# A change to a kernel

A Trainium2 kernel in Tile. Each change is traced through the code before it is run; then its result is given, and at the end why.

## The inputs

From the reference program:

~~~python
D_MODEL = 1024
BATCH = 1
SEQ = 256
DEPTH = 1
MEM_LEN = 256
MEM_HEADS = 4
MEM_HEAD_DIM = D_MODEL // MEM_HEADS
A_HEADS = 8
A_HEAD_DIM = 64
A_WIDTH = A_HEADS * A_HEAD_DIM
MOBA_BLOCK = 256
MOBA_TOPK = 3
B_HEADS = 4
B_QK_DIM = 64
B_V_DIM = 2 * B_QK_DIM
B_QK_WIDTH = B_HEADS * 2 * B_QK_DIM
B_WIDTH = B_HEADS * B_V_DIM
MIX_WIDTH = A_WIDTH + B_WIDTH
IN_WIDTH = 3 * A_WIDTH + 2 * B_QK_WIDTH + B_WIDTH
IN_SPLITS = [A_WIDTH, 2 * A_WIDTH, 3 * A_WIDTH, 3 * A_WIDTH + B_QK_WIDTH, 3 * A_WIDTH + 2 * B_QK_WIDTH]
N_ATT_HEADS = A_HEADS + B_HEADS
REL_BUCKETS = 32
REL_MAX_DIST = 128
D_FF = -(-8 * D_MODEL // (3 * 256)) * 256
Q_BLOCK = 128
EPS = 1e-6
NEG_INF = -1e30
kernel_name = "hybrid_moba_diffattn_parallel_heads"
_drawn_inputs = setup_inputs
def setup_inputs(seed: int = 0) -> dict:
    key = jax.random.key(seed)
    ks = jax.random.split(key, 24)
    f32 = jnp.float32
    def w(k, shape, fan_in):
        return jax.random.normal(k, shape, f32) * (fan_in ** -0.5)
    def gain(k, shape):
        return 1.0 + 0.02 * jax.random.normal(k, shape, f32)
    return {
        "x": jax.random.normal(ks[0], (BATCH, SEQ, D_MODEL), f32),
        "mem": jax.random.normal(ks[1], (BATCH, MEM_LEN, D_MODEL), f32),
        "mix_norm_g": gain(ks[2], (DEPTH, D_MODEL)),
        "w_in": w(ks[3], (DEPTH, D_MODEL, IN_WIDTH), D_MODEL),
        "moba_out_g": gain(ks[4], (DEPTH, A_WIDTH)),
        "diff_lambda": 0.1 * jax.random.normal(ks[5], (DEPTH, 4, B_QK_DIM), f32),
        "diff_subln_g": gain(ks[6], (DEPTH, B_V_DIM)),
        "w_out": w(ks[7], (DEPTH, MIX_WIDTH, D_MODEL), MIX_WIDTH),
        "rel_bias_table": 0.5 * jax.random.normal(ks[8], (REL_BUCKETS, N_ATT_HEADS), f32),
        "cross_norm_g": gain(ks[9], (DEPTH, D_MODEL)),
        "mem_norm_g": gain(ks[10], (DEPTH, D_MODEL)),
        "w_cq": w(ks[11], (DEPTH, D_MODEL, MEM_HEADS * MEM_HEAD_DIM), D_MODEL),
        "w_ck": w(ks[12], (DEPTH, D_MODEL, MEM_HEADS * MEM_HEAD_DIM), D_MODEL),
        "w_cv": w(ks[13], (DEPTH, D_MODEL, MEM_HEADS * MEM_HEAD_DIM), D_MODEL),
        "w_co": w(ks[14], (DEPTH, MEM_HEADS * MEM_HEAD_DIM, D_MODEL), MEM_HEADS * MEM_HEAD_DIM),
        "ffn_norm_g": gain(ks[15], (DEPTH, D_MODEL)),
        "w_gate": w(ks[16], (DEPTH, D_MODEL, D_FF), D_MODEL),
        "w_up": w(ks[17], (DEPTH, D_MODEL, D_FF), D_MODEL),
        "w_down": w(ks[18], (DEPTH, D_FF, D_MODEL), D_FF),
        "final_norm_g": gain(ks[19], (D_MODEL,)),
    }
def setup_inputs(seed=0):
    import zlib
    import numpy as np
    out = dict(_drawn_inputs(seed))
    spreads = {}
    factors = {'moba_out_g': 5.146,
     'diff_subln_g': 5.799,
     'cross_norm_g': 8.0,
     'mem_norm_g': 8.0,
     'ffn_norm_g': 4.955,
     'final_norm_g': 2.853}
    for name, (base, spread) in spreads.items():
        noise = np.random.default_rng([zlib.crc32(name.encode()), seed]).standard_normal(out[name].shape)
        drawn = base * np.exp(spread * noise) if base else spread * noise
        out[name] = __import__('jax').numpy.asarray(drawn.astype(out[name].dtype))
    for name, factor in factors.items():
        out[name] = (out[name] * factor).astype(out[name].dtype)
    return out
~~~

## The kernel

This version passes the check below. Lines that stand in the diff are not repeated here, as marked.

~~~python
import math
from contextlib import ExitStack
import numpy as np
import concourse.bass as bass
import concourse.tile as tile
from concourse import mybir
from concourse.masks import make_identity
from concourse._compat import with_exitstack
FT = mybir.dt.float32
FR = mybir.dt.float32r
AF = mybir.ActivationFunctionType
OP = mybir.AluOpType
AX = mybir.AxisListType
P = 128
D = 1024
S = 256
KT = D // P
FF = 2816
NFF = FF // P
EPS = 1e-6
NEG = -1e30
LAMBDA_INIT = 0.8 - 0.6 * math.exp(0.0)
def rel_buckets():
    n = np.arange(S)
    big = np.maximum(n, 16).astype(np.float32) / np.float32(16)
    large = 16 + (np.log(big) / np.float32(math.log(128 / 16)) * np.float32(16)).astype(np.int32)
    return np.where(n < 16, n, np.minimum(large, 31))
@with_exitstack
def layer(ctx: ExitStack, tc: tile.TileContext, x, mem, mix_norm_g, w_in, moba_out_g, diff_lambda,
          diff_subln_g, w_out, rel_bias_table, cross_norm_g, mem_norm_g, w_cq, w_ck, w_cv, w_co,
          ffn_norm_g, w_gate, w_up, w_down, final_norm_g, out):
    nc = tc.nc
    ctx.enter_context(tc.manual_schedule())
    const = ctx.enter_context(tc.tile_pool(name="const", bufs=1))
    slots = ctx.enter_context(tc.tile_pool(name="slots", bufs=1))
    wpool = ctx.enter_context(tc.tile_pool(name="wpool", bufs=3))
    small = ctx.enter_context(tc.tile_pool(name="small", bufs=3))
    dram = ctx.enter_context(tc.tile_pool(name="dram", bufs=1, space=bass.MemoryType.DRAM))
    ps = ctx.enter_context(tc.tile_pool(name="ps", bufs=1, space=bass.MemoryType.PSUM))
    def slot(i, dt=FR):
        return slots.tile([P, KT, S], dt, name=f"b{i}", tag=f"b{i}")
    def acc(name="acc"):
        return ps.tile([P, 2, 256], FT, name=name, tag="acc", bufs=3)
    def att(name="att"):
        return ps.tile([P, 2, 256], FT, name=name, tag="att", bufs=3)
    def obank(name="ob"):
        return ps.tile([P, 512], FT, name=name, tag="ob", bufs=2)
    chunks = []
    def cols(w, c):
        return w[0, :, c * 256:(c + 1) * 256].rearrange("(k p) c -> p k c", p=P), (KT, 256)
    def rows(w, r, c, nk, nc_):
        return (w[0, r * P:(r + nk) * P, c * nc_:(c + 1) * nc_].rearrange("(k p) c -> p k c", p=P),
                (nk, nc_))
    for base in (0, 6):
        qk = [cols(w_in, base + i) for i in range(4)]
        chunks += [qk[0], qk[2], qk[1], qk[3]]
# ... lines 57 to 70 stand in the diff
            return
        state["dma"] = i + 1
        src, (a, b) = chunks[i]
        t = wpool.tile([P, a, b], FT, name="wr", tag="wr")
        n = a // parts
# ... lines 76 to 139 stand in the diff
    bias = mx.tile([P, 12, 256], FT, name="bias")
    sd = strip_d[:, :, :]
    for q in range(P // NR):
# ... lines 143 to 156 stand in the diff
        r = const.tile([P, n], FT, name=name)
# ... lines 158 to 164 stand in the diff
            nc.tensor.matmul(pr[:, 0, t * P:(t + 1) * P], ones, dg, start=True, stop=True)
        R = const.tile([P, 1, 256], FT, name=name)
        nc.scalar.activation(R[:, 0, :], pr[:, 0, :], AF.Copy)
        return R
    def transposed(src, j, bank):
# ... lines 170 to 177 stand in the diff
            nc.scalar.activation(dH[:, k, :], srcs[:, a, :], AF.Copy, scale=g(gi + k))
            nc.vector.scalar_tensor_tensor(dL[:, k, :], srcs[:, a, :], g(gi + k), dH[:, k, :],
                                           op0=OP.mult, op1=OP.subtract)
# ... lines 181 to 266 stand in the diff
            nc.vector.tensor_tensor_reduce(out=e[:, cs], in0=b[:, cs], in1=bias[:, bh, (1 - t) * P:256],
                                           op0=OP.add, op1=OP.min, scale=-1.0, scalar=3e38,
                                           accum_out=nm[:, t:t + 1])
        for t in range(2):
            cs = slice(t * P, t * P + (t + 1) * P)
# ... lines 272 to 291 stand in the diff
            cs = slice(t * P, t * P + (t + 1) * P)
# ... lines 293 to 364 stand in the diff
            for t in range(2):
                nc.tensor.transpose(bank[:, a, t * P:(t + 1) * P],
                                    on[:, e // 4, t, (e % 4) * P:(e % 4 + 1) * P], ident)
        for a in range(2):
            e = 2 * e2 + a
            gi = g(G_MOBA + e) if e < 4 else g(G_SUB)
# ... lines 371 to 430 stand in the diff
            xs = xT[:, 2 * i:2 * i + 2, :]
            nc.vector.tensor_tensor(xs, o, xs, op=OP.add)
            split_g(dH, dL, i, xs, gi)
# ... lines 434 to 446 stand in the diff
                                 start=a == 0, stop=a == 1)
# ... lines 448 to 469 stand in the diff
            n = 0
            for kt in (2 * hd, 2 * hd + 1):
                for a, k in ((q2[0], KH), (q2[1], KH), (q2[0], KL)):
                    nc.tensor.matmul(b[:, t, :], a[:, kt, t * P:(t + 1) * P], k[:, kt, :],
                                     start=n == 0, stop=n == 5)
                    n += 1
# ... lines 476 to 482 stand in the diff
        rc = small.tile([P, 2], FT, name="rc", tag="rc", bufs=4)
        nc.vector.reciprocal(rc, lc[:, hd, :])
# ... lines 485 to 594 stand in the diff
_OUTS = [((1, 256, 1024), 'float32')]
def kernel(**inputs):
    import numpy as _np
    import concourse.bacc as _bacc
    import concourse.tile as _tile
    from concourse import mybir as _mybir
    from concourse.bass_utils import run_bass_kernel_spmd as _run
    nc = _bacc.Bacc("TRN2", target_bir_lowering=False, num_devices=1)
    arrays, args = {}, []
    for name in _INS:
        a = _np.ascontiguousarray(inputs[name])
        arrays[f"in_{name}_dram"] = a
        args.append(nc.dram_tensor(f"in_{name}_dram", a.shape, _mybir.dt.from_np(a.dtype),
                                   kind="ExternalInput").ap())
    for i, (shape, dtype) in enumerate(_OUTS):
        dt = _mybir.dt.from_np(_np.dtype(dtype))
        args.append(nc.dram_tensor(f"out_{i}_dram", shape, dt, kind="ExternalOutput").ap())
    with _tile.TileContext(nc) as tc:
        layer(tc, *args)
    r = _run(nc, [arrays], core_ids=[0])
    return r.results[0]["out_0_dram"]
~~~

## The check

Each version is built for the chip and then run in the instruction-level simulator with its race detector on. The run must end, and the outputs must be finite and agree with the reference within bounds. A version can fail by a data race, a semaphore race, a deadlock, NaN or inf, wrong values, a read of memory that it has not written, or a refusal by the build. The simulator fills memory that was never written with NaN and refuses most reads of bytes that still belong to an earlier tile. Tile gives a tile its slot at its first write; tiles of one tag take their slots in the order in which the code first writes them, while other ready work may be reordered; a deadlock over slots is found when the kernel is built.

## Change 1, to the kernel above

~~~diff
--- before.py
+++ after.py
@@ -57,14 +57,17 @@
         v0 = 2 if base == 0 else 5
         chunks += [rows(w_in, 0, v0, 4, 512), rows(w_in, 4, v0, 4, 512)]
     chunks += [cols(w_ck, i) for i in range(4)]
-    chunks += [rows(w_cv, 4 * k, c, 4, 512) for c in range(2) for k in range(2)]
-    for w in (w_out, w_cq, w_co):
+    chunks += [rows(w_cv, 4 * k, 0, 4, 512) for k in range(2)]
+    for w in (w_out, w_cq):
         chunks += [cols(w, i) for i in range(4)]
+    chunks += [rows(w_cv, 4 * k, 1, 4, 512) for k in range(2)]
+    chunks += [cols(w_co, i) for i in range(4)]
     for j in range(NFF // 2):
         chunks += [cols(w_gate, j), cols(w_up, j)]
     chunks += [rows(w_down, 2 * j, 0, 2, 1024) for j in range(NFF // 2)]
+    NP = 4
     raws, ready = {}, {}
-    state = {"dma": 0, "split": 0, "use": 0}
+    state = {"dma": 0, "part": 0, "use": 0, "slot": 0, "credit": 0.0}
     def wdma(parts=1):
         i = state["dma"]
         if i >= len(chunks):
@@ -76,64 +79,96 @@
         for q in range(parts):
             nc.sync.dma_start(t[:, q * n:(q + 1) * n, :], src[:, q * n:(q + 1) * n, :])
         raws[i] = t
-    def wsplit(parts=2):
-        i = state["split"]
+    def wpart():
+        i, q = divmod(state["part"], NP)
         if i >= len(chunks):
             return
-        state["split"] = i + 1
-        _, (a, b) = chunks[i]
-        t = raws.pop(i)
-        h = wpool.tile([P, a, b], FR, name="wh", tag="wh")
-        l = wpool.tile([P, a, b], FR, name="wl", tag="wl")
-        n = a // parts
-        for q in range(parts):
-            s = slice(q * n, (q + 1) * n)
-            nc.scalar.activation(h[:, s, :], t[:, s, :], AF.Copy)
-            nc.vector.tensor_tensor(l[:, s, :], t[:, s, :], h[:, s, :], op=OP.subtract)
-        ready[i] = (h, l)
-        wdma()
+        state["part"] += 1
+        a, b = chunks[i][1]
+        if q == 0:
+            ready[i] = (wpool.tile([P, a, b], FR, name="wh", tag="wh"),
+                        wpool.tile([P, a, b], FR, name="wl", tag="wl"))
+        n = a * b // NP
+        t, h, l = (v.rearrange("p a b -> p (a b)")[:, q * n:(q + 1) * n] for v in (raws[i], *ready[i]))
+        nc.scalar.activation(h, t, AF.Copy)
+        nc.vector.tensor_tensor(l, t, h, op=OP.subtract)
+        if q == NP - 1:
+            raws.pop(i)
+            wdma()
+    todo = {}
+    def at(slot, fn, *args):
+        todo.setdefault(max(slot, state["slot"] + 1), []).append((fn, args))
+    def later(n, fn, *args):
+        at(state["slot"] + n, fn, *args)
+    def tick():
+        state["slot"] += 1
+        for fn, args in todo.pop(state["slot"], ()):
+            fn(*args)
+        use = state["use"]
+        lead = state["part"] - NP * use
+        state["credit"] += 1.0 if use == 1 else 0.5 if lead >= 6 else 0.75
+        while state["credit"] >= 1.0:
+            state["credit"] -= 1.0
+            if state["part"] < NP * (use + 2):
+                wpart()
     def wuse():
         i = state["use"]
         state["use"] = i + 1
-        while state["split"] < min(i + 3, len(chunks)):
-            wsplit()
+        while state["part"] < NP * (i + 1):
+            wpart()
         return ready.pop(i)
+    def run(steps):
+        for fn, args in steps:
+            fn(*args)
+            tick()
+    gvA = const.tile([8, P], FT, name="gvA")
+    nc.scalar.dma_start(gvA, mix_norm_g[0].rearrange("(k p) -> k p", p=P))
     xn = slot(0, FT)
-    for t in range(2):
-        nc.sync.dma_start(xn[:, 4 * t:4 * t + 4, :].rearrange("p a b -> p (a b)"),
-                          x[0, t * P:(t + 1) * P, :])
-    wdma(4)
+    xv = xn.rearrange("p a b -> p (a b)").rearrange("p (t c) -> p t c", t=2)
+    xsrc = x[0].rearrange("(t p) c -> p t c", p=P)
+    nc.sync.dma_start(xv[:, :, 0:512], xsrc[:, :, 0:512])
+    src, (wa_, wb_) = chunks[0]
+    w0 = wpool.tile([P, wa_, wb_], FT, name="wr", tag="wr")
+    nc.sync.dma_start(w0[:, 0:2], src[:, 0:2])
+    nc.sync.dma_start(w0[:, 2:4], src[:, 2:4])
+    nc.sync.dma_start(xv[:, :, 512:1024], xsrc[:, :, 512:1024])
+    nc.sync.dma_start(w0[:, 4:8], src[:, 4:8])
+    raws[0] = w0
+    state["dma"] = 1
     wdma(2)
+    wdma()
     memn = slot(3, FT)
+    warm = const.tile([P, 1], FT, name="warm")
+    nc.vector.memset(warm, 0.0)
+    nc.scalar.activation(warm, warm, AF.Exp)
     ident = const.tile([P, P], FT, name="ident")
     make_identity(nc, ident)
     ones = const.tile([P, P], FT, name="ones")
     nc.gpsimd.memset(ones, 1.0)
     mhalf = const.tile([P, 8], FT, name="mhalf")
     nc.gpsimd.memset(mhalf, -0.5)
-    gv = const.tile([37, P], FT, name="gv")
-    r = 0
-    for g in (mix_norm_g, cross_norm_g, mem_norm_g, ffn_norm_g, moba_out_g, diff_subln_g):
-        n = g.shape[1] // P
-        nc.scalar.dma_start(gv[r:r + n, :], g[0].rearrange("(k p) -> k p", p=P))
-        r += n
     tT = const.tile([12, 32], FT, name="tT")
     nc.gpsimd.dma_start(tT, rel_bias_table.rearrange("b h -> h b"))
+    gvB = const.tile([29, P], FT, name="gvB")
+    r = 0
+    for g in (cross_norm_g, mem_norm_g, ffn_norm_g, moba_out_g, diff_subln_g):
+        n = g.shape[1] // P
+        nc.scalar.dma_start(gvB[r:r + n, :], g[0].rearrange("(k p) -> k p", p=P))
+        r += n
     lp = const.tile([P, 4, 64], FT, name="lp")
     nc.gpsimd.dma_start(lp.rearrange("p a b -> p (a b)"),
                         bass.AP(tensor=diff_lambda.tensor, offset=diff_lambda.offset,
                                 ap=[[0, P], [1, 256]]))
     mixer = ExitStack()
     mx = mixer.enter_context(tc.tile_pool(name="mixer", bufs=1))
-    sq = const.tile([P, D], FT, name="sq")
-    strip = sq[0:12, 0:384]
-    nc.vector.memset(strip, NEG)
+    strip = mx.tile([12, 384], FT, name="strip")
+    nc.gpsimd.memset(strip, NEG)
     bk = rel_buckets()
     for b in range(32):
         d = np.nonzero(bk == b)[0]
         if len(d):
             lo, hi = 255 - int(d[-1]), 255 - int(d[0]) + 1
-            nc.vector.tensor_copy(strip[:, lo:hi], tT[:, b:b + 1].to_broadcast([12, hi - lo]))
+            nc.gpsimd.tensor_copy(strip[:, lo:hi], tT[:, b:b + 1].to_broadcast([12, hi - lo]))
     NR = 32
     strip_d = dram.tile([NR, 12, 384], FT, name="strip_d")
     nc.gpsimd.dma_start(strip_d.rearrange("r h c -> h r c"), strip[:, None, :].to_broadcast([12, NR, 384]))
@@ -143,14 +178,18 @@
         nc.gpsimd.dma_start(bias[q * NR:(q + 1) * NR], bass.AP(
             tensor=sd.tensor, offset=sd.offset + 127 - q * NR,
             ap=[[12 * 384 - 1, NR], [384, 12], [1, 256]]))
-    gp = att("gp")
-    nc.tensor.transpose(gp[:, 0, 0:37], gv, ident[:37, :37])
+    sq = const.tile([P, D], FT, name="sq")
     gT = const.tile([P, 37], FT, name="gT")
-    nc.vector.tensor_copy(gT, gp[:, 0, 0:37])
-    nc.vector.tensor_scalar(gT[:, 36:37], gT[:, 36:37], 1.0 - LAMBDA_INIT, None, op0=OP.mult)
     G_MIX, G_CROSS, G_MEM, G_FFN, G_MOBA, G_SUB = 0, 8, 16, 24, 32, 36
     def g(i):
         return gT[:, i:i + 1]
+    def load_g(gv, r, n):
+        gp = acc("gp")
+        nc.tensor.transpose(gp[:, 0, 0:n], gv, ident[:n, :n])
+        nc.vector.tensor_copy(gT[:, r:r + n], gp[:, 0, 0:n])
+    def load_g_rest():
+        load_g(gvB, 8, 29)
+        nc.vector.tensor_scalar(gT[:, 36:37], gT[:, 36:37], 1.0 - LAMBDA_INIT, None, op0=OP.mult)
     def rstd(ssum, n, width, name):
         t = small.tile([P, n], FT, name=name + "v", tag=f"rv{n}")
         nc.vector.tensor_scalar(t, ssum, 1.0 / width, EPS, op0=OP.mult, op1=OP.add)
@@ -158,7 +197,7 @@
         nc.gpsimd.tensor_tensor(r, t, mhalf[:, :n], op=OP.pow)
         return r
     def row_bcast(r2, name):
-        pr = att("pr")
+        pr = obank("pr").rearrange("p (a b) -> p a b", a=2)
         for t in range(2):
             dg = small.tile([P, P], FT, name="dg", tag="dg", bufs=2)
             nc.vector.tensor_scalar(dg, ident, r2[:, t:t + 1], None, op0=OP.mult)
@@ -170,8 +209,7 @@
         for a in range(2):
             for t in range(2):
                 nc.tensor.transpose(bank[:, a, t * P:(t + 1) * P],
-                                    src[:, 4 * t:4 * t + 4, :].rearrange("p a b -> p (a b)")
-                                    [:, (2 * j + a) * P:(2 * j + a + 1) * P], ident)
+                                    src[:, t, (2 * j + a) * P:(2 * j + a + 1) * P], ident)
     def split_g(dH, dL, j, srcs, gi):
         for a in range(2):
             k = 2 * j + a
@@ -181,86 +219,86 @@
     def split(dH, dL, src):
         nc.scalar.activation(dH, src, AF.Copy)
         nc.vector.tensor_tensor(dL, src, dH, op=OP.subtract)
-    def ws(o, w, c, a, kts, start=True, stop=True, group=True):
+    def ws(o, w, a, k, first, last):
         (h, l), (aH, aL) = w, a
-        n = len(kts)
-        for i, k in enumerate(kts):
+        for c in range(2):
             cs = slice(c * P, (c + 1) * P)
             for q, (m, b) in enumerate(((h, aH), (h, aL), (l, aH))):
-                nc.tensor.matmul(o, m[:, k, cs], b[:, k, :],
-                                 start=start and i == 0 and q == 0,
-                                 stop=stop and i == n - 1 and q == 2, skip_group_check=not group)
+                nc.tensor.matmul(o[:, c, :], m[:, k, cs], b[:, k, :], start=first and c == 0 and q == 0,
+                                 stop=last and q == 2, skip_group_check=True)
+    def ws_steps(o, w, a, kts=range(KT)):
+        return [(ws, (o, w, a, k, k == 0, k == KT - 1)) for k in kts]
     def as_(o, a, ka, ts, w, kw, cs, start, stop):
         (aH, aL), (h, l) = a, w
         for q, (m, b) in enumerate(((aH, h), (aL, h), (aH, l))):
             nc.tensor.matmul(o, m[:, ka, ts], b[:, kw, cs], start=start and q == 0,
                              stop=stop and q == 2)
+    def flat(t):
+        return t.rearrange("p a b -> p (a b)")
     xT = const.tile([P, KT, S], FT, name="xT")
     hH, hL = slot(1), slot(2)
     h = (hH, hL)
-    for j in range(4):
-        bank = (att if j % 2 else acc)()
-        transposed(xn, j, bank)
-        split_g(hH, hL, j, bank, G_MIX)
-        nc.vector.tensor_copy(xT[:, 2 * j:2 * j + 2, :], bank)
-        if j == 0:
-            wsplit(4)
-    ss = const.tile([P, 2], FT, name="ssx")
-    for t in range(2):
-        nc.scalar.activation(sq, xn[:, 4 * t:4 * t + 4, :].rearrange("p a b -> p (a b)"), AF.Square,
-                             accum_out=ss[:, t:t + 1])
-    rx = rstd(ss, 2, D, "rx")
-    wsplit(2)
-    for t in range(2):
-        nc.sync.dma_start(memn[:, 4 * t:4 * t + 4, :].rearrange("p a b -> p (a b)"),
-                          mem[0, t * P:(t + 1) * P, :])
-    ls = const.tile([P, 4], FT, name="ls")
-    for i in range(2):
-        nc.vector.scalar_tensor_tensor(sq[:, :64], lp[:, 2 * i, :], 1.0, lp[:, 2 * i + 1, :], op0=OP.mult,
-                                       op1=OP.mult, accum_out=ls[:, i:i + 1])
-    nc.scalar.activation(ls[:, 2:4], ls[:, 0:2], AF.Exp)
+    xb = {}
+    def x_t(j):
+        xb[j] = att("xb") if j < 3 else obank("xb").rearrange("p (a b) -> p a b", a=2)
+        transposed(xv, j, xb[j])
+        split_g(hH, hL, j, xb[j], G_MIX)
+    def x_keep(j):
+        nc.vector.tensor_copy(xT[:, 2 * j:2 * j + 2, :], xb.pop(j))
+    RX = {}
+    def x_stats():
+        ss = const.tile([P, 2], FT, name="ssx")
+        for t in range(2):
+            nc.scalar.activation(sq, xv[:, t, :], AF.Square, accum_out=ss[:, t:t + 1])
+        RX[1] = rstd(ss, 2, D, "rx")
+    def x_row():
+        RX[0] = row_bcast(RX[1], "RX")
     lam = const.tile([P, 1], FT, name="lam")
-    nc.vector.tensor_sub(lam, ls[:, 2:3], ls[:, 3:4])
-    nc.vector.tensor_scalar(lam, lam, LAMBDA_INIT, None, op0=OP.add)
-    RX = {}
-    def qk_chunk(name, is_q):
-        w = wuse()
-        o = acc()
-        for c in range(2):
-            ws(o[:, c, :], w, c, h, range(KT))
-        if not RX:
-            RX[0] = row_bcast(rx, "RX")
+    def load_lambda():
+        ls = const.tile([P, 4], FT, name="ls")
+        for i in range(2):
+            nc.vector.scalar_tensor_tensor(sq[:, :64], lp[:, 2 * i, :], 1.0, lp[:, 2 * i + 1, :], op0=OP.mult,
+                                           op1=OP.mult, accum_out=ls[:, i:i + 1])
+        nc.scalar.activation(ls[:, 2:4], ls[:, 0:2], AF.Exp)
+        nc.vector.tensor_sub(lam, ls[:, 2:3], ls[:, 3:4])
+        nc.vector.tensor_scalar(lam, lam, LAMBDA_INIT, None, op0=OP.add)
+    def qk_evac(o, name, is_q):
         d = mx.tile([P, 2, 256], FT, name=name, tag="q" if is_q else "k", bufs=2)
         R = RX[0].to_broadcast([P, 2, 256])
         if is_q:
             nc.vector.scalar_tensor_tensor(d, o, 0.125, R, op0=OP.mult, op1=OP.mult)
         else:
             nc.vector.tensor_tensor(d, o, R, op=OP.mult)
-        return d
-    def v_chunk(name):
+        QK[name] = d
+    QK = {}
+    def qk_chunk(name, is_q, delay=1):
+        w = wuse()
+        o = acc()
+        run(ws_steps(o, w, h))
+        later(delay, qk_evac, o, name, is_q)
+    V = slot(7, FT).rearrange("p a b -> p (a b)").rearrange("p (m t c) -> p m t c", m=2, t=2)
+    def as_chunks(a):
         os_ = [acc(), acc()]
         for k4 in range(2):
             w = wuse()
-            for t in range(2):
-                o = os_[t].rearrange("p a b -> p (a b)")
-                for k in range(4):
-                    as_(o, h, 4 * k4 + k, slice(t * P, (t + 1) * P), w, k, slice(0, 512),
-                        k4 == 0 and k == 0, k4 == 1 and k == 3)
-        v = mx.tile([P, 2, 512], FT, name=name, tag="v")
-        for t in range(2):
-            nc.scalar.activation(v[:, t, :], os_[t].rearrange("p a b -> p (a b)"), AF.Copy,
-                                 scale=rx[:, t:t + 1])
-        return v
+            run([(as_, (flat(os_[t]), a, 4 * k4 + k, slice(t * P, (t + 1) * P), w, k, slice(0, 512),
+                        k4 == 0 and k == 0, k4 == 1 and k == 3)) for k in range(4) for t in range(2)])
+        return os_
+    def v_chunk(m):
+        os_ = as_chunks(h)
+        for t in range(2):
+            nc.scalar.activation(V[:, m, t, :], flat(os_[t]), AF.Copy, scale=RX[1][:, t:t + 1])
     lsum = const.tile([P, 16, 2], FT, name="lsum")
     rl = const.tile([P, 16, 2], FT, name="rl")
-    E = {}
-    def logits(i, bh, qT, kT, c, half):
+    E, PT = {}, {}
+    def logits(i, bh, q, k, c, half):
+        qT, kT = QK[q], QK[k]
         rs = slice(half * 64, half * 64 + 64)
-        b = att().rearrange("p a b -> p (a b)")
+        b = flat(att())
         for t in range(2):
             nc.tensor.matmul(b[:, t * P:t * P + (t + 1) * P], qT[rs, c, t * P:(t + 1) * P],
                              kT[rs, c, 0:(t + 1) * P], start=True, stop=True)
-        e = mx.tile([P, 384], FT, name="e", tag="e", bufs=8)
+        e = mx.tile([P, 384], FT, name="e", tag="e", bufs=5)
         nm = small.tile([P, 2], FT, name="nm", tag="nm", bufs=4)
         for t in range(2):
             cs = slice(t * P, t * P + (t + 1) * P)
@@ -272,20 +310,21 @@
             nc.scalar.activation(e[:, cs], e[:, cs], AF.Exp, bias=nm[:, t:t + 1], scale=-1.0,
                                  accum_out=lsum[:, i, t:t + 1])
         E[i] = e
-    def pv(e, v, cs, o, oc):
-        b = att().rearrange("p a b -> p (a b)")
+    def p_t(i):
+        e = E.pop(i)
+        b = flat(att())
         for q in range(3):
             nc.tensor.transpose(b[:, q * P:(q + 1) * P], e[:, q * P:(q + 1) * P], ident)
-        pt = mx.tile([P, 384], FT, name="pt", tag="pt", bufs=2)
-        nc.scalar.activation(pt, b[:, 0:384], AF.Copy)
-        nc.tensor.matmul(o[0][:, oc], pt[:, 0:P], v[:, 0, cs], start=True, stop=True)
-        nc.tensor.matmul(o[1][:, oc], pt[:, P:2 * P], v[:, 0, cs], start=True, stop=False)
-        nc.tensor.matmul(o[1][:, oc], pt[:, 2 * P:3 * P], v[:, 1, cs], start=False, stop=True)
-    def moba_pv(hd, va, o):
-        pv(E.pop(hd), va, slice(hd * 64, hd * 64 + 64), o, slice(hd * 64, hd * 64 + 64))
-    def diff_pv(hd, vb, o):
-        e0, e1 = E.pop(8 + 2 * hd), E.pop(9 + 2 * hd)
+        PT[i] = mx.tile([P, 384], FT, name="pt", tag="pt", bufs=8)
+        nc.scalar.activation(PT[i], b[:, 0:384], AF.Copy)
+    def pv(i, v, o, cs):
+        pt = PT.pop(i)
+        nc.tensor.matmul(o[0][:, cs], pt[:, 0:P], v[:, 0, cs], start=True, stop=True)
+        nc.tensor.matmul(o[1][:, cs], pt[:, P:2 * P], v[:, 0, cs], start=True, stop=False)
+        nc.tensor.matmul(o[1][:, cs], pt[:, 2 * P:3 * P], v[:, 1, cs], start=False, stop=True)
+    def diff_mix(hd):
         i0, i1 = 8 + 2 * hd, 9 + 2 * hd
+        e0, e1 = E[i0], E.pop(i1)
         nc.vector.reciprocal(rl[:, i0:i1 + 1, :], lsum[:, i0:i1 + 1, :])
         nc.vector.tensor_scalar(rl[:, i1, :], rl[:, i1, :], lam, None, op0=OP.mult)
         for t in range(2):
@@ -293,72 +332,37 @@
             nc.vector.tensor_scalar(e1[:, cs], e1[:, cs], rl[:, i1, t:t + 1], None, op0=OP.mult)
             nc.vector.scalar_tensor_tensor(e0[:, cs], e0[:, cs], rl[:, i0, t:t + 1], e1[:, cs],
                                            op0=OP.mult, op1=OP.subtract)
-        pv(e0, vb, slice(hd * P, hd * P + P), o, slice(hd * P, hd * P + P))
-    mixH, mixL = None, None
-    qa, ka = qk_chunk("qa", True), qk_chunk("ka", False)
-    for i in range(4):
-        logits(i, i, qa, ka, i // 2, i % 2)
-    qa, ka = qk_chunk("qa", True), qk_chunk("ka", False)
-    for i in range(4):
-        logits(4 + i, 4 + i, qa, ka, i // 2, i % 2)
-    ssm = const.tile([P, 2], FT, name="ssm")
-    for t in range(2):
-        mt = memn[:, 4 * t:4 * t + 4, :].rearrange("p a b -> p (a b)")
-        nc.scalar.activation(sq, mt, AF.Square, accum_out=ssm[:, t:t + 1])
-    rm = rstd(ssm, 2, D, "rm")
-    for t in range(2):
-        mt = memn[:, 4 * t:4 * t + 4, :].rearrange("p a b -> p (a b)")
-        nc.vector.tensor_scalar(mt, mt, rm[:, t:t + 1], None, op0=OP.mult)
-    va = v_chunk("va")
-    oa = [obank(), obank()]
-    for i in range(4):
-        moba_pv(i, va, oa)
-    mH, mL = slot(4), slot(5)
-    m = (mH, mL)
-    def mem_t(j):
-        bank = att()
-        transposed(memn, j, bank)
-        split_g(mH, mL, j, bank, G_MEM)
-    qb = qk_chunk("qb", True)
-    for i in range(4, 8):
-        moba_pv(i, va, oa)
-    kb = qk_chunk("kb", False)
-    on = mx.tile([P, 2, 2, 512], FT, name="on")
-    nc.vector.reciprocal(rl[:, 0:8, :], lsum[:, 0:8, :])
-    ssa = const.tile([P, 2], FT, name="ssa")
-    for t in range(2):
-        nc.vector.tensor_tensor(on[:, 0, t, :].rearrange("p (h d) -> p h d", d=64),
-                                oa[t].rearrange("p (h d) -> p h d", d=64),
-                                rl[:, 0:8, t:t + 1].to_broadcast([P, 8, 64]), op=OP.mult)
-        nc.scalar.activation(sq[:, :512], on[:, 0, t, :], AF.Square, accum_out=ssa[:, t:t + 1])
-    ra = rstd(ssa, 2, 512, "ra")
-    for i in range(4):
-        logits(8 + i, 8 + i // 2, qb, kb, i // 2, i % 2)
-    for t in range(2):
-        nc.vector.tensor_scalar(on[:, 0, t, :], on[:, 0, t, :], ra[:, t:t + 1], None, op0=OP.mult)
-    qb, kb = qk_chunk("qb", True), qk_chunk("kb", False)
-    for i in range(4):
-        logits(12 + i, 10 + i // 2, qb, kb, i // 2, i % 2)
-    vb = v_chunk("vb")
-    mem_t(0)
-    mem_t(1)
-    ob = [obank(), obank()]
-    diff_pv(0, vb, ob)
-    diff_pv(1, vb, ob)
-    mem_t(2)
-    mem_t(3)
-    KH, KL = slot(0), slot(3)
-    def mem_k(c):
-        w = wuse()
-        o = acc()
-        for q in range(2):
-            ws(o[:, q, :], w, q, m, range(KT))
-        split(KH[:, 2 * c:2 * c + 2, :], KL[:, 2 * c:2 * c + 2, :], o)
-    mem_k(0)
-    diff_pv(2, vb, ob)
-    diff_pv(3, vb, ob)
-    mixH, mixL = slot(1), slot(2)
+    on = slot(6, FT).rearrange("p a b -> p (a b)").rearrange("p (m t c) -> p m t c", m=2, t=2)
+    O = {}
+    def moba_norm():
+        nc.vector.reciprocal(rl[:, 0:8, :], lsum[:, 0:8, :])
+        ssa = const.tile([P, 2], FT, name="ssa")
+        for t in range(2):
+            nc.vector.tensor_tensor(on[:, 0, t, :].rearrange("p (h d) -> p h d", d=64),
+                                    O["a"][t].rearrange("p (h d) -> p h d", d=64),
+                                    rl[:, 0:8, t:t + 1].to_broadcast([P, 8, 64]), op=OP.mult)
+            nc.scalar.activation(sq[:, :512], on[:, 0, t, :], AF.Square, accum_out=ssa[:, t:t + 1])
+        O["ra"] = rstd(ssa, 2, 512, "ra")
+    def moba_scale():
+        for t in range(2):
+            nc.vector.tensor_scalar(on[:, 0, t, :], on[:, 0, t, :], O["ra"][:, t:t + 1], None, op0=OP.mult)
+    def diff_stats():
+        ssb = const.tile([P, 2, 4], FT, name="ssb")
+        for t in range(2):
+            for hd in range(4):
+                nc.scalar.activation(sq[:, :P], O["b"][t][:, hd * P:(hd + 1) * P], AF.Square,
+                                     accum_out=ssb[:, t, hd:hd + 1])
+        O["rb"] = rstd(ssb.rearrange("p a b -> p (a b)"), 8, P, "rb")
+    def diff_scale():
+        for t in range(2):
+            nc.vector.tensor_tensor(on[:, 1, t, :].rearrange("p (h d) -> p h d", d=P),
+                                    O["b"][t].rearrange("p (h d) -> p h d", d=P),
+                                    O["rb"][:, 4 * t:4 * t + 4, None].to_broadcast([P, 4, P]), op=OP.mult)
+    M = {}
     def mix_t(e2):
+        if "mix" not in M:
+            M["mix"] = (slot(1), slot(2))
+        mixH, mixL = M["mix"]
         bank = att()
         for a in range(2):
             e = 2 * e2 + a
@@ -371,60 +375,109 @@
             nc.scalar.activation(mixH[:, e, :], bank[:, a, :], AF.Copy, scale=gi)
             nc.vector.scalar_tensor_tensor(mixL[:, e, :], bank[:, a, :], gi, mixH[:, e, :],
                                            op0=OP.mult, op1=OP.subtract)
-    mem_k(1)
-    ssb = const.tile([P, 2, 4], FT, name="ssb")
+    memv = flat(memn).rearrange("p (t c) -> p t c", t=2)
+    def mem_load():
+        nc.sync.dma_start(memv, mem[0].rearrange("(t p) c -> p t c", p=P))
+    def mem_stats():
+        ssm = const.tile([P, 2], FT, name="ssm")
+        for t in range(2):
+            nc.scalar.activation(sq, memv[:, t, :], AF.Square, accum_out=ssm[:, t:t + 1])
+        M["r"] = rstd(ssm, 2, D, "rm")
+    def mem_scale(t):
+        nc.vector.tensor_scalar(memv[:, t, :], memv[:, t, :], M["r"][:, t:t + 1], None, op0=OP.mult)
+    m = (slot(4), slot(5))
+    def mem_t(j):
+        bank = att()
+        transposed(memv, j, bank)
+        split_g(*m, j, bank, G_MEM)
+    for j in range(4):
+        at(8 + j, x_keep, j)
+    at(4, x_stats)
+    at(7, x_row)
+    at(13, load_g_rest)
+    at(14, load_lambda)
+    at(16, mem_load)
+    for c in range(2):
+        for i in range(4):
+            at(18 + 16 * c + i, logits, 4 * c + i, 4 * c + i, f"qa{c}", f"ka{c}", i // 2, i % 2)
+            at(23 + 16 * c + i, p_t, 4 * c + i)
+    at(43, mem_stats)
     for t in range(2):
-        for hd in range(4):
-            nc.scalar.activation(sq[:, :P], ob[t][:, hd * P:(hd + 1) * P], AF.Square,
-                                 accum_out=ssb[:, t, hd:hd + 1])
-    rb = rstd(ssb.rearrange("p a b -> p (a b)"), 8, P, "rb")
-    mix_t(0)
-    mix_t(1)
-    for t in range(2):
-        nc.vector.tensor_tensor(on[:, 1, t, :].rearrange("p (h d) -> p h d", d=P),
-                                ob[t].rearrange("p (h d) -> p h d", d=P),
-                                rb[:, 4 * t:4 * t + 4, None].to_broadcast([P, 4, P]), op=OP.mult)
-    mem_k(2)
-    mix_t(2)
-    mem_k(3)
-    mix_t(3)
+        at(46 + t, mem_scale, t)
+    def heads(key):
+        O[key] = [obank("oh"), obank("oh")]
+    at(49, heads, "a")
+    for i in range(8):
+        at(50 + i, lambda i: pv(i, V[:, 0], O["a"], slice(i * 64, i * 64 + 64)), i)
+    at(59, moba_norm)
+    for j in range(4):
+        at(60 + j, mem_t, j)
+    at(64, moba_scale)
+    for c in range(2):
+        for i in range(4):
+            at(66 + 16 * c + i, logits, 8 + 4 * c + i, 8 + 2 * c + i // 2, f"qb{c}", f"kb{c}", i // 2, i % 2)
+        for i in range(2):
+            hd = 2 * c + i
+            at(69 + 16 * c + 2 * i, diff_mix, hd)
+            at(72 + 16 * c + 2 * i, p_t, 8 + 2 * hd)
+    at(97, heads, "b")
+    for hd in range(4):
+        at(98 + hd, lambda hd: pv(8 + 2 * hd, V[:, 1], O["b"], slice(hd * P, hd * P + P)), hd)
+    at(103, diff_stats)
+    at(106, diff_scale)
+    for j in range(4):
+        at(107 + 2 * j, mix_t, j)
+    load_g(gvA, 0, 8)
+    x_t(0)
+    wpart()
+    x_t(1)
+    wpart()
+    at(1, x_t, 2)
+    at(2, x_t, 3)
+    qk_chunk("qa0", True, 3)
+    qk_chunk("ka0", False)
+    qk_chunk("qa1", True)
+    qk_chunk("ka1", False)
+    v_chunk(0)
+    qk_chunk("qb0", True)
+    qk_chunk("kb0", False)
+    qk_chunk("qb1", True)
+    qk_chunk("kb1", False)
+    v_chunk(1)
+    KH, KL = slot(0), slot(3)
+    for c in range(4):
+        w = wuse()
+        o = acc()
+        run(ws_steps(o, w, m))
+        split(KH[:, 2 * c:2 * c + 2, :], KL[:, 2 * c:2 * c + 2, :], o)
     mixer.close()
     late = ctx.enter_context(tc.tile_pool(name="late", bufs=1))
+    cross = ExitStack()
+    cx = cross.enter_context(tc.tile_pool(name="cross", bufs=1))
+    def cross_ops():
+        return tuple(cx.tile([P, KT, S], FR, name="c" + n, tag="c" + n) for n in "HL")
     gfin = late.tile([P, D], FT, name="gfin")
     nc.gpsimd.dma_start(gfin, bass.AP(tensor=final_norm_g.tensor, offset=final_norm_g.offset,
                                       ap=[[0, P], [1, D]]))
-    VH, VL = slot(6), slot(7)
-    VHv = VH.rearrange("p k s -> p (k s)").rearrange("p (t c) -> p t c", t=2)
-    VLv = VL.rearrange("p k s -> p (k s)").rearrange("p (t c) -> p t c", t=2)
+    VH, VL = (flat(slot(i)).rearrange("p (t c) -> p t c", t=2) for i in (6, 7))
     def mem_v(c):
-        os_ = [acc(), acc()]
-        for k4 in range(2):
-            w = wuse()
-            for t in range(2):
-                o = os_[t].rearrange("p a b -> p (a b)")
-                for k in range(4):
-                    as_(o, m, 4 * k4 + k, slice(t * P, (t + 1) * P), w, k, slice(0, 512),
-                        k4 == 0 and k == 0, k4 == 1 and k == 3)
-        for t in range(2):
-            split(VHv[:, t, c * 512:(c + 1) * 512], VLv[:, t, c * 512:(c + 1) * 512],
-                  os_[t].rearrange("p a b -> p (a b)"))
+        os_ = as_chunks(m)
+        for t in range(2):
+            split(VH[:, t, c * 512:(c + 1) * 512], VL[:, t, c * 512:(c + 1) * 512], flat(os_[t]))
     mem_v(0)
-    mem_v(1)
-    def pair(a, evac, late_kts):
+    def pair(a, evac, late_kts=(6, 7)):
         w0, w1 = wuse(), wuse()
         o = [acc(), acc()]
         early = [k for k in range(KT) if k not in late_kts]
-        for kts, st, sp in ((early, True, False), (late_kts, False, True)):
+        for kts in (early, late_kts):
             for i, w in enumerate((w0, w1)):
-                for c in range(2):
-                    ws(o[i][:, c, :], w, c, a, kts, start=st and c == 0, stop=sp, group=False)
-        for i in range(2):
-            evac(i, o[i])
+                run(ws_steps(o[i], w, a, kts))
+                if kts is late_kts:
+                    evac(i, o[i])
     def single(a, evac, i):
         w = wuse()
         o = acc()
-        for c in range(2):
-            ws(o[:, c, :], w, c, a, range(KT))
+        run(ws_steps(o, w, a))
         evac(i, o)
     def residual(sqacc, dH, dL, gi):
         def evac(i, o):
@@ -434,13 +487,12 @@
             s2 = late.tile([P, 2, 256], FT, name="s2", tag="s2", bufs=2)
             nc.scalar.activation(s2, xs, AF.Square)
             if i == 0:
-                nc.vector.tensor_copy(sqacc, s2)
+                nc.gpsimd.tensor_copy(sqacc, s2)
             else:
-                nc.vector.tensor_tensor(sqacc, sqacc, s2, op=OP.add)
+                nc.gpsimd.tensor_tensor(sqacc, sqacc, s2, op=OP.add)
         return evac
     def token_rstd(sqacc, name):
         b = att()
-        n = 0
         for t in range(2):
             for a in range(2):
                 nc.tensor.matmul(b[:, 0, 2 * t:2 * t + 2], sqacc[:, a, t * P:(t + 1) * P], ones[:, 0:2],
@@ -448,22 +500,20 @@
         c = small.tile([P, 2], FT, name="tr", tag="tr", bufs=2)
         nc.vector.tensor_copy(c, b[:, 0, 0:4:2])
         return rstd(c, 2, D, name)
-    mix = (mixH, mixL)
-    h2 = (slot(4), slot(5))
+    h2 = cross_ops()
     sqa = const.tile([P, 2, 256], FT, name="sqa")
     ev = residual(sqa, *h2, G_CROSS)
-    pair(mix, ev, [6, 7])
-    for i in (2, 3):
-        single(mix, ev, i)
+    for i in range(4):
+        single(M["mix"], ev, i)
     q2 = (slot(1), slot(2))
     def q_evac(i, o):
         split(q2[0][:, 2 * i:2 * i + 2, :], q2[1][:, 2 * i:2 * i + 2, :], o)
-    pair(h2, q_evac, [6, 7])
-    r1 = token_rstd(sqa, "r1")
     r1s = const.tile([P, 2], FT, name="r1s")
-    nc.vector.tensor_scalar(r1s, r1, 1.0 / 16.0, None, op0=OP.mult)
+    def cross_rstd():
+        r1 = token_rstd(sqa, "r1")
+        nc.vector.tensor_scalar(r1s, r1, 1.0 / 16.0, None, op0=OP.mult)
     lc = const.tile([P, 4, 2], FT, name="lc")
-    PC = {}
+    PC, PS = {}, {}
     def cross_logits(hd):
         b = att()
         for t in range(2):
@@ -476,7 +526,7 @@
         nm = small.tile([P, 2], FT, name="nmc", tag="nmc", bufs=4)
         nc.vector.tensor_reduce(nm, b, axis=AX.X, op=OP.max, negate=True)
         nc.vector.tensor_tensor(nm, nm, r1s, op=OP.mult)
-        e = late.tile([P, 2, 256], FT, name="ec", tag="ec", bufs=4)
+        e = cx.tile([P, 2, 256], FT, name="ec", tag="ec", bufs=3)
         for t in range(2):
             nc.scalar.activation(e[:, t, :], b[:, t, :], AF.Exp, bias=nm[:, t:t + 1],
                                  scale=r1s[:, t:t + 1], accum_out=lc[:, hd, t:t + 1])
@@ -485,110 +535,132 @@
         for t in range(2):
             nc.vector.tensor_scalar(e[:, t, :], e[:, t, :], rc[:, t:t + 1], None, op0=OP.mult)
         PC[hd] = e
-    oT = (slot(4), slot(5))
-    def cross_pv(hd):
+    def cross_t(hd):
         e = PC.pop(hd)
         b = att()
         for mt in range(2):
             for t in range(2):
                 nc.tensor.transpose(b[:, mt, t * P:(t + 1) * P], e[:, t, mt * P:(mt + 1) * P], ident)
-        pH = late.tile([P, 2, 256], FR, name="pH", tag="pH", bufs=2)
-        pL = late.tile([P, 2, 256], FR, name="pL", tag="pL", bufs=2)
-        split(pH, pL, b)
+        PS[hd] = (cx.tile([P, 2, 256], FR, name="pH", tag="pH", bufs=3),
+                  cx.tile([P, 2, 256], FR, name="pL", tag="pL", bufs=3))
+        split(*PS[hd], b)
+    oT = []
+    def cross_pv(hd):
+        if not oT:
+            oT.extend(cross_ops())
+        pH, pL = PS.pop(hd)
         o = obank("oc").rearrange("p (a b) -> p a b", a=2)
         for dv in range(2):
             cs = slice(hd * 256 + dv * P, hd * 256 + (dv + 1) * P)
             n = 0
             for mt in range(2):
-                for v, p_ in ((VHv, pH), (VHv, pL), (VLv, pH)):
+                for v, p_ in ((VH, pH), (VH, pL), (VL, pH)):
                     nc.tensor.matmul(o[:, dv, :], v[:, mt, cs], p_[:, mt, :], start=n == 0, stop=n == 5)
                     n += 1
         split(oT[0][:, 2 * hd:2 * hd + 2, :], oT[1][:, 2 * hd:2 * hd + 2, :], o)
-    cross_logits(0)
-    cross_logits(1)
-    for i in (2, 3):
-        single(h2, q_evac, i)
-    cross_pv(0)
-    cross_logits(2)
-    cross_logits(3)
-    cross_pv(1)
-    cross_pv(2)
-    cross_pv(3)
+    later(7, cross_rstd)
+    pair(h2, q_evac)
+    later(2, cross_logits, 0)
+    later(4, cross_logits, 1)
+    single(h2, q_evac, 2)
+    later(1, cross_t, 0)
+    later(2, cross_logits, 2)
+    later(4, cross_t, 1)
+    single(h2, q_evac, 3)
+    later(1, cross_t, 2)
+    later(3, cross_logits, 3)
+    later(5, cross_pv, 0)
+    later(7, cross_pv, 1)
+    later(10, cross_t, 3)
+    mem_v(1)
     h3 = (slot(1), slot(2))
     sqb = const.tile([P, 2, 256], FT, name="sqb")
     ev = residual(sqb, *h3, G_FFN)
-    pair(oT, ev, [6, 7])
+    later(3, cross_pv, 2)
+    later(5, cross_pv, 3)
+    pair(oT, ev)
     for i in (2, 3):
         single(oT, ev, i)
+    cross.close()
+    ff = ctx.enter_context(tc.tile_pool(name="ff", bufs=1))
     aHs = [slot(3), slot(4), slot(6)]
-    aLs = [slot(5), slot(7), late.tile([P, 6, S], FR, name="aL")]
+    aLs = [slot(5), slot(7), ff.tile([P, 6, S], FR, name="aL")]
     def act(j):
         k = 2 * j % KT
         return aHs[2 * j // KT][:, k:k + 2, :], aLs[2 * j // KT][:, k:k + 2, :]
     R2 = {}
     def glu(j, og, ou):
         R = R2[0].to_broadcast([P, 2, 256])
-        t1 = late.tile([P, 2, 256], FT, name="t1", tag="t1", bufs=2)
-        sg = late.tile([P, 2, 256], FT, name="sg", tag="sg", bufs=2)
-        ag = late.tile([P, 2, 256], FT, name="ag", tag="ag", bufs=2)
+        t1 = ff.tile([P, 2, 256], FT, name="t1", tag="t1", bufs=2)
+        sg = ff.tile([P, 2, 256], FT, name="sg", tag="sg", bufs=2)
+        ag = ff.tile([P, 2, 256], FT, name="ag", tag="ag", bufs=2)
         nc.vector.tensor_tensor(t1, og, R, op=OP.mult)
         nc.scalar.activation(sg, t1, AF.Silu)
         nc.vector.tensor_tensor(sg, sg, R, op=OP.mult)
         nc.vector.tensor_tensor(ag, ou, sg, op=OP.mult)
         split(*act(j), ag)
+    def ffn_rstd():
+        R2[1] = token_rstd(sqb, "r2")
+    def ffn_row():
+        R2[0] = row_bcast(R2[1], "R2")
+    x2n = slot(0, FT)
+    x2v = flat(x2n).rearrange("p (t c) -> p t c", t=2)
+    def x2_t(i):
+        b = obank("xb")
+        for q in range(4):
+            t, k = divmod(i * 4 + q, KT)
+            nc.tensor.transpose(b[:, q * P:(q + 1) * P], xT[:, k, t * P:(t + 1) * P], ident)
+        nc.scalar.activation(flat(x2n)[:, i * 512:(i + 1) * 512], b, AF.Copy)
+    later(7, ffn_rstd)
+    later(11, ffn_row)
     box = []
-    pair(h3, lambda i, o: box.append(o), [6, 7])
-    r2 = token_rstd(sqb, "r2")
-    R2[0] = row_bcast(r2, "R2")
+    pair(h3, lambda i, o: box.append(o))
     glu(0, *box)
-    x2n = slot(0, FT)
     for j in range(1, NFF // 2):
         og, ou = acc(), att()
+        if j <= 4:
+            later(5, x2_t, j - 1)
         for o in (og, ou):
             w = wuse()
-            for c in range(2):
-                ws(o[:, c, :], w, c, h3, range(KT))
-        if j <= 4:
-            b = obank("xb")
-            for q in range(4):
-                t, k = divmod((j - 1) * 4 + q, KT)
-                nc.tensor.transpose(b[:, q * P:(q + 1) * P], xT[:, k, t * P:(t + 1) * P], ident)
-            nc.scalar.activation(x2n.rearrange("p a b -> p (a b)")[:, (j - 1) * 512:j * 512], b, AF.Copy)
+            run(ws_steps(o, w, h3))
         glu(j, og, ou)
     ys = [[acc("y"), acc("y")], [att("y"), att("y")]]
     nd = NFF // 2
-    x2v = x2n.rearrange("p a b -> p (a b)").rearrange("p (t c) -> p t c", t=2)
-    ssf = const.tile([P, 4], FT, name="ssf")
-    def down(w, j, t, c):
-        o = ys[t][c].rearrange("p a b -> p (a b)")
-        for k in range(2):
-            as_(o, act(j), k, slice(t * P, (t + 1) * P), w, k, slice(c * 512, (c + 1) * 512),
+    ssf = const.tile([P, 6], FT, name="ssf")
+    def down(w, j, t, lo, n, ks=range(2)):
+        o = flat(ys[t][lo // 512])[:, lo % 512:lo % 512 + n]
+        for k in ks:
+            as_(o, act(j), k, slice(t * P, (t + 1) * P), w, k, slice(lo, lo + n),
                 j == 0 and k == 0, j == nd - 1 and k == 1)
-    def fin_a(t, c):
-        xs = x2v[:, t, c * 512:(c + 1) * 512]
-        nc.vector.tensor_tensor(xs, ys[t][c].rearrange("p a b -> p (a b)"), xs, op=OP.add)
-        nc.scalar.activation(sq[:, :512], xs, AF.Square, accum_out=ssf[:, 2 * t + c:2 * t + c + 1])
-    def fin_b(t):
+    def fin_sum(t, i, lo, n):
+        xs = x2v[:, t, lo:lo + n]
+        nc.vector.tensor_tensor(xs, flat(ys[t][lo // 512])[:, lo % 512:lo % 512 + n], xs, op=OP.add)
+        nc.scalar.activation(sq[:, :n], xs, AF.Square, accum_out=ssf[:, 3 * t + i:3 * t + i + 1])
+        nc.vector.tensor_tensor(xs, xs, gfin[:, lo:lo + n], op=OP.mult)
+    def fin_out(t, n):
         s1 = small.tile([P, 1], FT, name="sf", tag="sf", bufs=2)
-        nc.vector.tensor_tensor(s1, ssf[:, 2 * t:2 * t + 1], ssf[:, 2 * t + 1:2 * t + 2], op=OP.add)
+        nc.vector.tensor_reduce(s1, ssf[:, 3 * t:3 * t + n], axis=AX.X, op=OP.add)
         rf = rstd(s1, 1, D, f"rf{t}")
         for c in range(2):
-            cs = slice(c * 512, (c + 1) * 512)
-            xs = x2v[:, t, cs]
-            nc.vector.scalar_tensor_tensor(xs, xs, rf, gfin[:, cs], op0=OP.mult, op1=OP.mult)
-            (nc.sync if c == 0 else nc.scalar).dma_start(out[0, t * P:(t + 1) * P, cs], xs)
+            xs = x2v[:, t, c * 512:(c + 1) * 512]
+            if c == 0:
+                nc.vector.tensor_scalar(xs, xs, rf, None, op0=OP.mult)
+                nc.sync.dma_start(out[0, t * P:(t + 1) * P, 0:512], xs)
+            else:
+                nc.scalar.activation(xs, xs, AF.Copy, scale=rf)
+                nc.scalar.dma_start(out[0, t * P:(t + 1) * P, 512:1024], xs)
     for j in range(nd - 2):
         w = wuse()
-        for t in range(2):
-            for c in range(2):
-                down(w, j, t, c)
+        run([(down, (w, j, t, c * 512, 512, [k])) for k in range(2) for t in range(2) for c in range(2)])
     wa, wb = wuse(), wuse()
-    for t in range(2):
-        for c in range(2):
-            down(wa, nd - 2, t, c)
-            down(wb, nd - 1, t, c)
-            fin_a(t, c)
-        fin_b(t)
+    for t, pieces in enumerate((((0, 512), (512, 512)), ((0, 512), (512, 256), (768, 256)))):
+        for i, (lo, n) in enumerate(pieces):
+            down(wa, nd - 2, t, lo, n)
+            tick()
+            down(wb, nd - 1, t, lo, n)
+            tick()
+            fin_sum(t, i, lo, n)
+        fin_out(t, len(pieces))
 _INS = ['x', 'mem', 'mix_norm_g', 'w_in', 'moba_out_g', 'diff_lambda', 'diff_subln_g', 'w_out',
         'rel_bias_table', 'cross_norm_g', 'mem_norm_g', 'w_cq', 'w_ck', 'w_cv', 'w_co', 'ffn_norm_g',
         'w_gate', 'w_up', 'w_down', 'final_norm_g']
~~~

### Trace

1. Hunks in order.
 - Chunk list: `w_cv` column half 1 moves behind `w_cq`. Splitting goes in quarters by `wpart`, driven by `tick` and `wuse`; tags `wr`, `wh`, `wl`, 3 buffers each.
 - Loads: `gv` becomes `gvA` [8] and `gvB` [29]; `x` is viewed as [P,2,1024]; `strip` gets its own tile and moves to gpsimd.
 - `row_bcast` moves to tag `ob`; `gp` to `acc`.
 - `ws` works by k over both halves of one bank with a single start.
 - Attention work becomes timed calls; `e` has 5 buffers, `pt` 8; `V` and `on` live in b7 and b6.
 - Cross part: pool `cross`, with `cH`/`cL` shared by `h2` and `oT`; `sqacc` sums on gpsimd.
 - FFN and tail: pool `ff`, timed `x2_t` and row broadcast, the last token tile in pieces 512, 256, 256.

2. Chunk order against use. `w_in` takes 0-11 and `w_ck` 12-15; `w_cv` half 0 is 16-17, `w_out` 18-21, `w_cq` 22-25, `w_cv` half 1 26-27, `w_co` 28-31, gate/up from 32. The calls are ten w_in calls, four `w_ck`, `mem_v(0)`, four singles on mix, pair plus two singles on `h2`, `mem_v(1)`, pair plus two on `oT`. The order agrees.
 Raw tiles: chunk 0 is `w0`, two `wdma` fetch 1 and 2, and each finished chunk i calls `wdma` for i+3, so `raws[i]` exists at its first quarter.

3. First trips. `x_t(0)` and `x_t(1)` write h rows 0-3. Ticks 1 and 2 run `x_t(2)` and `x_t(3)`, before steps k=4 and k=6. `x_stats` is at 4, `x_row` at 7, and the `qa0` evacuation at 8+3=11, so `RX[0]` exists. The `xb` tiles fill three `att` and one `ob`; `pr` takes the other `ob`. `x_keep` at 8-11 ends them before the first logits at 18.

4. Middle trips. Ends of the calls: qa0 8, ka0 16, qa1 24, ka1 32, v0 48, qb0 56, kb0 64, qb1 72, kb1 80, v1 96. `ka0` is evacuated at 17, logits at 18; `ka1` at 33, logits 34; `kb0` at 65, logits 66; `kb1` at 81, logits 82. `v_chunk(0)` is evacuated at 48, before `pv` at 50; `v_chunk(1)` at 96, before 98. Each timed read has its writer emitted earlier.

5. Could `e` or `pt` run out of slots? Four `e` are live at most: logits 18-21, `p_t` 23-26. At slot 69 logits 11 was registered before `diff_mix`, which needs only 8 and 9. Eight `pt` are made by 42 and consumed at 50-57. `acc` rotates gp, qa0, ka0, gp, qa1, ka1; qa0 leaves at 11 and its bank is taken at 16. No shortage.

6. Reuse of the numbered slots. `mix_t` at 107 takes b1/b2, last read by `v_chunk(1)` at 96. `KL` takes b3 after `mem_t(3)` at 63. `VH`/`VL` take b6/b7 near slot 144, after `mix_t(3)` at 113. `oT` is created by `cross_pv(0)` during `mem_v(1)`, after the last `h2` matmul. `cross_pv(0)` and `(1)` read V columns 0-511 only; `(2)` and `(3)` follow `mem_v(1)`. In `pair(oT)` `cross_pv(2)` comes at tick 3, before k=4, and `(3)` at tick 5, before the late k=6,7.

7. PSUM flags in `ws`: `start=first and c == 0 and q == 0`. The Trainium skill's PSUM page says the first flag clears the bits of the whole 2 KiB bank and that a matmul without it overwrites where the bit is clear. Half c=1 therefore overwrites at k=0 and then adds. `pair` starts with k=0 and stops with k=7. Sums are right.

8. Weight slots in `pair`. `if state["part"] < NP * (use + 2)` admits chunk use+1, while both use-2 and use-1 are live: four chunks on three slots. In `pair(h3)` use is 34 and part starts at exactly 136; at 0.75 a tick the fifth quarter, chunk 35, comes at tick 6 or 7. It needs the slot of chunk 32, whose last matmul is step 14. Does this close a cycle?

9. The passing code also wrote chunk i+3 inside the second `wuse`, before any matmul of `w0` was emitted, so waiting on later-emitted reads can be built. New is `ffn_row` at tick 11: `dg` on VectorE, emitted after chunk 35's subtract, feeds a matmul emitted before step 14. Under rigid queue order that would be a cycle: subtract waits for step 14, step 14 for the broadcast matmul, that for `dg`. By the stated rule only first writes of one tag keep their order and other ready work may be reordered. `dg` has its own tag and its inputs, so it need not stand behind the unslotted chunk. The data dependencies themselves hold no cycle. What `tc.manual_schedule()` restricts is not printed, so some risk stays.

10. The other pairs: `cross_rstd` puts only its own matmuls on TensorE, needing `sqa` from earlier; `cross_pv(3)` at tick 5 precedes the earliest fourth chunk at tick 6. Neither forms a loop even in rigid order.

11. Space. The mixer pool is now strip 1536, bias 12288, q and k 8192, e 7680, pt 12288: 41984 bytes. Before, e and bias took 12288 each, q and k 8192, pt 3072, v 4096, `on` 8192: 48128. Late plus cross is 8192+16384+6144+12288=43008. With slots 65536, wpool 73728, const about 22400 and small about 2000, the sum stays near 206700, under about 208 KiB.

12. Operands. The gpsimd additions touch SBUF only: `strip`, `tT`, `sqacc`, `s2`. `fin_sum` has one PSUM input. `activation(..., AF.Copy, scale=rf)` has the form `v_chunk` used. `gvB` rows 8+8+8+4+1=29 land at column 8, matching `G_CROSS`. `ssf` columns 0-1 and 3-5 are written before `fin_out` reads 0:2 and 3:6.

13. Tail pieces. Bank ys[1][1] starts at j=0 over 512 columns; the last two chunks go in halves 512-767 and 768-1023. No new start occurs, so the bits stay set and each half accumulates. `fin_sum` reads one half before the other half's matmuls, in one bank; Tile orders same-bank accesses of two engines. `as_` carries no `skip_group_check`, and a stop on half a group might trouble a group check; its rule is not printed. The stop flag has no effect on the hardware by the skill's PSUM page.

14. Weighing: no read lacks its writer, values and space hold. The riskiest new access is chunk 35's first write in `pair(h3)` with `dg` behind it, closed by the rule that other ready work may move ahead. The stop on a half-bank is the second risk. A pass is expected, with a build-time deadlock as the main alternative.

Verdict before the run: it passes the check (chance of passing: 66 in 100).

### Result

The version deadlocked.

~~~text
DeadlockException: Deadlock detected!
Tile wh_2805 (needed by I-2807, InstActivation from kernel.py::93) is waiting for a slot of tag 'wh' (without tag= or offset=, a tile's tag is its name) of pool 'wpool' (bufs=3); all of that tag's slots are held by wh_2613, wh_2688, wh_2763.
Tile wr_2865 (needed by I-2866, InstDMACopy from kernel.py::80) is waiting for a slot of tag 'wr' (without tag= or offset=, a tile's tag is its name) of pool 'wpool' (bufs=3); all of that tag's slots are held by wr_2653, wr_2728, wr_2797.
If the tiles on a line above must be live at the same time, raise bufs= for their tag or give some of them another tag.
  line 684, in kernel: with _tile.TileContext(nc) as tc:
~~~

## Trying a fix

Step 9 traced this cycle, then dismissed it. `wh_2805` is chunk 35, needed by I-2807; `wh_2613`, `wh_2688`, `wh_2763` are chunks 32 to 34. `wr_2865`, chunk 38, is the consequence. The repair must emit `ffn_row` after step 14; `later(11, ffn_row)` alone is at fault.

~~~diff
--- before.py
+++ after.py
@@ -613,5 +613,5 @@
         nc.scalar.activation(flat(x2n)[:, i * 512:(i + 1) * 512], b, AF.Copy)
     later(7, ffn_rstd)
-    later(11, ffn_row)
+    later(15, ffn_row)
     box = []
     pair(h3, lambda i, o: box.append(o))
~~~

At tick 15 every matmul that reads chunk 32 is already emitted, so chunk 35 gets its slot without waiting for `dg`. The row still precedes `glu(0)`, after tick 16. No tile is added; chunk 36 is admitted only after the pair ends. The main risk is a hidden second fault, such as a group check on the half-bank stops in the tail. A pass is more likely than not. Chance of passing: 77 in 100.

The patched version stopped with an error in the simulator.

~~~text
RuntimeError: I-4633: start=False matmul into y_4243 outside an open accumulation group in that PSUM bank (none started, already stopped, or the data belongs to another group): missing start=True?
~~~

### A second try, on top of the first

The deadlock is gone, so the first try cured it; the new message is a fault that it hid. `y_4243` is `ys[1][1]`, the only `y` bank finished in halves. Chunk 0 starts one group over its 512 columns. For columns 512 to 767, `down(wb, nd - 1, t, lo, n)` passes a stop at k=1 and closes that group. The piece (768, 256) then begins with `start=False` matmuls of `wa`, of which I-4633 must be the first: already stopped. Step 13 named this risk. The change's three-piece tail set it off. Each piece needs its own group, which can close before `fin_sum` reads it. With two groups open at once in one bank, the second start would clear the first group's bits, so each piece gets its own bank; `att` has three, and `acc` serves the first token tile.

~~~diff
--- before.py
+++ after.py
@@ -625,9 +625,10 @@
             run(ws_steps(o, w, h3))
         glu(j, og, ou)
-    ys = [[acc("y"), acc("y")], [att("y"), att("y")]]
+    cuts = (((0, 512), (512, 512)), ((0, 512), (512, 256), (768, 256)))
+    ys = [{lo: bank("y") for lo, _ in pieces} for bank, pieces in zip((acc, att), cuts)]
     nd = NFF // 2
     ssf = const.tile([P, 6], FT, name="ssf")
     def down(w, j, t, lo, n, ks=range(2)):
-        o = flat(ys[t][lo // 512])[:, lo % 512:lo % 512 + n]
+        o = flat(ys[t][lo])[:, 0:n]
         for k in ks:
             as_(o, act(j), k, slice(t * P, (t + 1) * P), w, k, slice(lo, lo + n),
@@ -635,5 +636,5 @@
     def fin_sum(t, i, lo, n):
         xs = x2v[:, t, lo:lo + n]
-        nc.vector.tensor_tensor(xs, flat(ys[t][lo // 512])[:, lo % 512:lo % 512 + n], xs, op=OP.add)
+        nc.vector.tensor_tensor(xs, flat(ys[t][lo])[:, 0:n], xs, op=OP.add)
         nc.scalar.activation(sq[:, :n], xs, AF.Square, accum_out=ssf[:, 3 * t + i:3 * t + i + 1])
         nc.vector.tensor_tensor(xs, xs, gfin[:, lo:lo + n], op=OP.mult)
@@ -652,7 +653,7 @@
     for j in range(nd - 2):
         w = wuse()
-        run([(down, (w, j, t, c * 512, 512, [k])) for k in range(2) for t in range(2) for c in range(2)])
+        run([(down, (w, j, t, lo, n, [k])) for k in range(2) for t in range(2) for lo, n in cuts[t]])
     wa, wb = wuse(), wuse()
-    for t, pieces in enumerate((((0, 512), (512, 512)), ((0, 512), (512, 256), (768, 256)))):
+    for t, pieces in enumerate(cuts):
         for i, (lo, n) in enumerate(pieces):
             down(wa, nd - 2, t, lo, n)
~~~

Every piece now starts once at chunk 0, adds in its own bank and stops once, before its only reader. Two `acc` and three `att` banks are within three each, and their earlier tiles are read by `glu` calls emitted before. A chunk now gives ten ticks instead of eight, but the cap on `part` still keeps three chunks live. The remaining risk is a further fault in the values, which no run has yet compared. Chance of passing: 86 in 100.

The patched version passed the check.

The run confirms that moving `ffn_row` and giving each tail piece its own bank clear both errors and keep the values in bounds; the patched version was not run on a chip. The price is the early row broadcast and a third `att` bank. "`later(11, ffn_row)` alone is at fault" is too strong: `NP * (use + 2)` still admits four chunks in `pair`, and could be mended there. "Each piece needs its own group" is too strong as well: `ws` stops half c=0 and then adds to half c=1 of the same bank, under one start, and passes with `skip_group_check=True`.

## Why change 1 failed

Two rules decide. Under `tc.manual_schedule()` each engine keeps emitted order, so a matmul ahead of a slot's release may not need work queued behind the waiting write; this is inferred from the message, and moving one call bore it out. Before, the row broadcast followed `pair`. Second, unless a matmul carries `skip_group_check=True`, as those of `ws` do, the simulator accepts it with `start=False` only into an open group of its bank; each `ys` bank used to stop once, over all its columns.

On a chip. The build stops while the instructions are being ordered, so no program exists and nothing reaches a chip.

The trace in hindsight. Step 8 had the four chunks on three slots, and step 9 traced the whole ring, then dropped it: "`dg` has its own tag and its inputs, so it need not stand behind the unslotted chunk". That read "may be reordered" as a promise that VectorE would move `dg` ahead. The printed `ctx.enter_context(tc.manual_schedule())` argued for emitted order, and the step set it down only as a remaining risk. Nor did `dg` surely have "its inputs": `R2[1]` comes from `ffn_rstd` at tick 7, so if chunk 35 begins at tick 6, that function's VectorE work stands behind the same subtract.

Step 14 carried the error into its pass.

Step 13's doubt about the group check was borne out once the build got past the deadlock. Its argument from the stop flag holds for the hardware but did not settle what the simulator accepts. For the tail, then, the last patch meets a check of the simulator and mends no fault that a chip would meet. The counts of step 8 hold on recount.

To carry over. When a prefetch guard counts chunks taken while a caller holds two at once, count live tiles against `bufs`. Under `tc.manual_schedule()`, then check in emitted order whether any work that the release waits for, on any engine, needs work queued behind the waiting write. When a bank's columns are finished in pieces, check that no piece's stop closes a group to which another must still add, unless those matmuls skip the group check.
